# A change to a kernel

A Trainium2 kernel in raw Bass. Each change is traced through the code before it is run; then its result is given, and at the end why.

## The inputs

From the reference program:

~~~python
D_MODEL = 1024
BATCH = 1
SEQ = 256
DEPTH = 2
D_MIX = 2 * D_MODEL
SSD_WIDTH = D_MIX // 2
SSD_HEAD_DIM = 64
SSD_HEADS = SSD_WIDTH // SSD_HEAD_DIM
SSD_GROUPS = 2
SSD_STATE = 64
SSD_CONV = 4
SSD_CHUNK = 128
D_XBC = SSD_WIDTH + 2 * SSD_GROUPS * SSD_STATE
D_SSD_IN = SSD_WIDTH + D_XBC + SSD_HEADS
MLSTM_WIDTH = D_MIX // 4
MLSTM_HEAD_DIM = 128
MLSTM_HEADS = MLSTM_WIDTH // MLSTM_HEAD_DIM
MLSTM_CONV = 4
MLSTM_CHUNK = 128
D_MLSTM_IN = 2 * MLSTM_WIDTH + 2 * MLSTM_HEADS
RWKV_WIDTH = D_MIX // 4
RWKV_HEAD_DIM = 64
RWKV_HEADS = RWKV_WIDTH // RWKV_HEAD_DIM
RWKV_DECAY_RANK = 64
RWKV_AAA_RANK = 64
RWKV_GATE_RANK = 128
D_RWKV_IN = 3 * RWKV_WIDTH + RWKV_DECAY_RANK + RWKV_AAA_RANK + RWKV_GATE_RANK
D_IN = D_SSD_IN + D_MLSTM_IN + D_RWKV_IN
D_FF = 2816
FFN_HALF = 0.5
EPS = 1e-6
RWKV_GN_EPS = 64e-5
_first_inputs = first_inputs
_narrow_inputs = first_inputs
DEPTH_2 = 1
ATTN_WIDTH = D_MODEL // 2
CONV_WIDTH = D_MODEL - ATTN_WIDTH
HEAD_DIM = 64
CONV_K = 3
def setup_inputs(seed=0):
    out = dict(first_inputs(seed))
    for name, value in second_inputs(seed + 1).items():
        if name != "x":
            out[name + "_2"] = value
    return out
def setup_inputs(seed=0):
    import zlib
    import numpy as np
    out = dict(_drawn_inputs(seed))
    spreads = {}
    factors = {}
    for name, (base, spread) in spreads.items():
        noise = np.random.default_rng([zlib.crc32(name.encode()), seed]).standard_normal(out[name].shape)
        drawn = base * np.exp(spread * noise) if base else spread * noise
        out[name] = jnp.asarray(drawn.astype(out[name].dtype))
    for name, factor in factors.items():
        out[name] = (out[name] * factor).astype(out[name].dtype)
    return out
~~~

## The kernel

This version passes the check below. Parts that the changes do not touch are left out, as marked.

~~~python
from contextlib import ExitStack
import numpy as np
import concourse.bass as bass
from concourse import mybir
F32 = mybir.dt.float32
I32 = mybir.dt.int32
F32R = mybir.dt.float32r
ALU = mybir.AluOpType
ACT = mybir.ActivationFunctionType
AX = mybir.AxisListType
T = 256
D = 1024
KT = D // 128
FF = 2816
NF = FF // 128
DEPTH = 2
SLOT = 2048
NSLOT = 3
AHEAD = 3
EARLY = 7
NEG = -1.0e30
EPS = 1e-6
GN_EPS = 64e-5
LOGW = float(-np.exp(-0.5))
def columns(spec):
    at, out = 0, {}
    for name, n in spec:
        out[name] = at
        at += n
    return out, at
LAYER_SPEC = [
    ("wq", 512), ("wk", 512), ("wv", 512), ("lora", 512), ("gup", 512), ("wdf", 512), ("wig", 512),
    ("n1", 8), ("nm", 8), ("n2", 8), ("sw", 40), ("mw", 16), ("sb", 10), ("mb", 4),
    ("sn", 8), ("sd", 8), ("mn", 4), ("mu", 14), ("w0", 4), ("a0", 4), ("kk", 4), ("ka", 4),
    ("rk", 4), ("lw", 4), ("lb", 4), ("zs", 1), ("zb", 1), ("ib", 1), ("al", 1),
]
LC, LN = columns(LAYER_SPEC)
SECOND_SPEC = [
    ("c", 8), ("bada", 48), ("gm", 8), ("cw", 12), ("cb", 4), ("gao", 4), ("gco", 4), ("gf", 8),
    ("fw", 132), ("fb", 44), ("gfin", 8), ("fn", 8),
]
SC, SN = columns(SECOND_SPEC)
CONST_SPEC = [
    ("id", 128), ("ones", 128), ("bones", 128), ("cen", 128), ("b2", 2), ("m0", 128), ("gs", 128), ("gi", 256),
    ("lm", 7 * 128), ("al", 384),
]
CC, CN = columns(CONST_SPEC)
# ... lines 48 to 54 stand in the diff
    out = []
    def ffn(f, gu, dn, l):
        for j in range(NF):
            out.append((gu, l, ("pair", j)))
            if f < 4 and j in ADA_UP:
# ... lines 60 to 67 stand in the diff
        out.extend(("w_in", l, ("two", n)) for n in range(20))
        out.extend(("w_out", l, ("deep", n)) for n in range(KT))
        ffn(2 * l + 1, "ffn2_w_gate_up", "ffn2_w_down", l)
    out.extend(("w_in_2", 0, ("two", n)) for n in IN2_ORDER)
    out.extend(("w_out_2", 0, ("two", n)) for n in range(4))
    ffn(4, "w_up_2", "w_down_2", 0)
    return out
SSD_X, SSD_DT, ML0, ML_IF, RW0 = 1024, 2304, 2320, 3344, 3352
IN_TILES = ([RW0 + 128 * i for i in range(14)] + [ML0 + 128 * i for i in range(4)] + [2048, 2176]
            + [SSD_X + 128 * i for i in range(8)] + [ML0 + 512 + 128 * i for i in range(4)] + [128 * i for i in range(8)])
class Signal:
    known = False
    def __init__(self, sem):
        self.sem, self.n, self.at = sem, 0, {}
    def up(self, *event):
        self.n += 1
        if event:
            self.at[event] = self.n
        return self.sem, 1
    def on(self, *event):
        return self.sem, self.at[event] if Signal.known else 1
    def last(self):
        return self.sem, self.n
    def clear(self):
        self.n, self.at = 0, {}
class Blank:
    def wait_ge(self, sem, n):
        return self
    def then_inc(self, sem, n):
        return self
    def matmul(self, *a, **k):
        return self
    def transpose(self, *a, **k):
        return self
    def activation(self, *a, **k):
        return self
    def tensor_tensor(self, *a, **k):
        return self
    def tensor_scalar(self, *a, **k):
        return self
    def scalar_tensor_tensor(self, *a, **k):
        return self
    def tensor_tensor_scan(self, *a, **k):
        return self
    def tensor_reduce(self, *a, **k):
        return self
    def tensor_copy(self, *a, **k):
        return self
    def reciprocal(self, *a, **k):
        return self
    def memset(self, *a, **k):
        return self
    def dma_start(self, *a, **k):
        return self
class Issue:
    def __init__(self, engine):
        self.do, self.passed = engine, {}
    def wait_ge(self, sem, n):
        if n > self.passed.get(id(sem), 0):
            self.passed[id(sem)] = n
            self.do.wait_ge(sem, n)
def in_turns(steps, turns, needs):
    done, out = dict.fromkeys(steps, 0), []
    while any(done[s] < steps[s] for s in steps):
        before = len(out)
        for s in turns:
            if done[s] < steps[s] and needs(s, done[s], done):
                out.append(s)
# ... lines 136 to 171 left out
def second_order_of(steps):
    attends = [f"att{j}" for j in range(4)]
    turns = ["proj", "conv", "att0", "att1", "proj", "att2", "att3", "norm0", "first", "norm1"]
    def needs(s, k, done):
        if s == "conv":
            return done["proj"] >= min(2 * in2_at(5, k) + 4, steps["proj"])
        if s in attends:
            j = attends.index(s)
# ... lines 180 to 190 left out
def hybrid_kernel(nc, xin, wst, lp, sp2, cst, out):
    ctx = ExitStack()
    with ctx:
# ... lines 194 to 198 left out
        def sig(name):
            signals.append(Signal(sem(name)))
# ... lines 201 to 203 left out
        f_pe, f_act, f_dve, f_pool = sig("f_pe"), sig("f_act"), sig("f_dve"), sig("f_pool")
# ... lines 205 to 216 left out
        s_slot = [sem(f"s_slot{i}") for i in range(NSLOT)]
        bank = [ctx.enter_context(nc.psum_tensor(f"bank{i}", [128, 512], F32)) for i in range(8)]
        ring = sb("ring", [128, NSLOT, SLOT])
# ... lines 220 to 231 left out
        MOD = sb("MOD", [128, 72])
# ... lines 233 to 294 left out
        sh1, sc1, gt1, sh2, sc2, gt2 = (MOD[:, 8 * i:8 * i + 8] for i in range(6))
        g1, g2 = MOD[:, 56:64], MOD[:, 64:72]
# ... lines 297 to 301 left out
        for q, i in enumerate(splits):
            if plan[i][0] == "w_out" and plan[i][2][1] == 0:
                first_of = q
            slot.append((q - first_of) % AHEAD)
# ... lines 306 to 314 left out
        def used(q):
# ... lines 316 to 323 left out
            return q_pe.on("tile", 2 * IN2_ORDER.index(what[1]) + 1) if name == "w_in_2" else b_pe.on("out", 2 * what[1] + 1)
# ... lines 325 to 340 left out
        def landed(i):
            return s_slot[i % NSLOT], 16 * (i // NSLOT + 1)
        def freed(i):
# ... lines 344 to 346 left out
            return f_pool.on("ada", what[1] // 6, what[1] % 6) if name == "w_ada_2" else p_pe.on("tile", l, 2 * what[1] + 1)
        def in_turn(q, free):
            return q < len(splits) and (free or plan[splits[q]][0] != "w_out" or plan[splits[q - AHEAD]][0] == "w_out")
        def act_high(e, q, free=False):
# ... lines 351 to 356 left out
            e.do.activation(WH[:, slot[q], 0:n], ring[:, i % NSLOT, 0:n], ACT.Copy).then_inc(*w_act.up("high", q))
        def low_part(e, signal, q):
            n, i = width(q), splits[q]
            e.wait_ge(*w_act.on("high", q))
            e.do.tensor_tensor(WL[:, slot[q], 0:n], ring[:, i % NSLOT, 0:n], WH[:, slot[q], 0:n].bitcast(F32),
# ... lines 362 to 373 left out
        def dve_rsqrt(e, signal, src, n, scale, bias, at, event, floor=False):
            v, y, t = (SM[:, at + i * n:at + i * n + n] for i in range(3))
            e.do.tensor_scalar(v, src, scale, bias, ALU.mult, ALU.max if floor else ALU.add).then_inc(*signal.up(*event, "read"))
# ... lines 377 to 394 left out
        def pe_rows(e, signal, event, o, cols):
            for n in range(cols.shape[1]):
                m = e.do.matmul(o[:, n * 128:n * 128 + 128], cols[:, n:n + 1].to_broadcast([128, 128]), ident, start=True, stop=True)
# ... lines 398 to 409 left out
        def act_begin(e):
            for half in range(2):
                at = slice(1024 * half, 1024 * half + 1024)
                e.wait_ge(*landed(0))
                e.do.activation(WH[:, 0, at], ring[:, 0, at], ACT.Copy).then_inc(*w_act.up("high", 0, half))
                e.wait_ge(s_x, 32)
                e.wait_ge(s_v, 16)
                for n in range(4 * half, 4 * half + 4):
                    e.do.activation(XNH[:, n, 0:T], X[:, n, :], ACT.Copy, scale=lpc("n1", n)).then_inc(*in_act.up("xnh", n))
# ... lines 419 to 424 left out
        def dve_begin(e):
            for half in range(2):
                at = slice(1024 * half, 1024 * half + 1024)
                e.wait_ge(*w_act.on("high", 0, half))
                e.do.tensor_tensor(WL[:, 0, at], ring[:, 0, at], WH[:, 0, at].bitcast(F32), ALU.subtract).then_inc(
# ... lines 430 to 455 left out
            e.do.memset(SM[:, 187:188], 0.5 * LOGW).then_inc(*in_pool.up())
            e.do.memset(BEGINS[:, :], 1.0).then_inc(*in_pool.up())
            e.wait_ge(*in_pool.last())
            e.do.memset(BEGINS.rearrange("p (c t) -> p c t", c=4)[:, :, 0:1], 0.0).then_inc(*in_pool.up("begins"))
        def sums_on(f):
            if f == 0:
                return in_pool.on("sum", KT - 2), in_act.on("sq", KT - 1)
            return o_pool.on("sum", f // 2, KT - 2) if f in (1, 3) else f_pool.on("sum", f - 1, KT - 2), (
                o_act.on("sq", f // 2, KT - 1) if f in (1, 3) else f_act.on("sq", f - 1, KT - 1))
        def x_low_on(f, k):
            if f == 0:
                return in_dve.on("xnl", k)
            if f == 4:
                return (b_pool if k % 2 else b_dve).on("xnl2", k)
            return o_dve.on("xnl", f // 2, k) if f in (1, 3) else f_dve.on("xnl", f - 1, k)
        def pe_ffn(e, f):
            gu, dn, l = ffn_names(f)
            for j in range(NF):
                q, b = turn_of(gu, l, ("pair", j)), bank[j % 6]
                if f + j:
                    e.wait_ge(*low_on(q))
                if j >= 6:
                    e.wait_ge(*(f_act.on("taken", f, j - 6) if f == 4 else f_dve.on("taken", f, j - 6)))
                elif f in (1, 3):
                    e.wait_ge(*o_dve.on("add", f // 2, j))
                elif f == 2:
                    e.wait_ge(*f_dve.on("add", f - 1, j))
                elif f == 4:
                    e.wait_ge(*b_dve.on("add", j + 6 if j < 2 else j))
                for h in range(2):
                    for k in range(KT):
                        if j + h == 0:
                            e.wait_ge(*x_low_on(f, k))
                            if f == 0:
                                e.wait_ge(*(w_dve.on("first half") if k < 4 else low_on(q)))
                        at = k * 256 + h * 128
                        m = three(e, b[:, h * T:h * T + T], q, slice(at, at + 128), XNH[:, k, 0:T], XNL[:, k, 0:T], k == 0, k == KT - 1)
                m.then_inc(*f_pe.up("gu", f, j))
                if f < 4 and j in ADA_UP:
                    pe_ada(e, f, ADA_UP.index(j))
                if f < 4 and j == root_at(f):
                    e.wait_ge(*sums_on(f)[0])
                    e.wait_ge(*sums_on(f)[1])
                    e.wait_ge(s_c, 16)
                    if f == 2:
                        e.wait_ge(*f_dve.on("add", f - 1, 6))
                    pe_rstd_sums(e, f_pe, ("sums", f), bank[6], [(ACC[:, :], SQ[:, 1, :])])
                if f < 4 and j == root_at(f) + 1:
                    e.wait_ge(*f_dve.on("rstd", f))
                    if f == 2:
                        e.wait_ge(*f_dve.on("add", f - 1, 7))
                    pe_rows(e, f_pe, ("rows", f), bank[7], row)
            for n in range(KT):
                b = bank[n]
                last = 18 + n if n < 4 else 12 + n
                if n < 6:
                    e.wait_ge(*(f_act.on("taken", f, last) if f == 4 else f_dve.on("taken", f, last)))
                elif n == 7 and f < 4:
                    e.wait_ge(*f_dve.on("ada", f))
                for h in range(2):
                    q = turn_of(dn, l, ("rows", n, h))
                    e.wait_ge(*low_on(q))
                    for k in range(11):
                        kk = 11 * h + k
                        if n == 0:
# ... lines 521 to 530 stand in the diff
            m.then_inc(*f_pe.up("ada", f, n))
        def dve_ada(e, f):
# ... lines 533 to 548 stand in the diff
            e.wait_ge(*f_pool.last())
            e.do.tensor_tensor(AD[:, n % 2, :], wt[:, 0:256], wt[:, 256:512], ALU.add).then_inc(*f_pool.up("ada", f, n))
        def next_scale(f, n):
            return gf1[:, n:n + 1] if f == 3 else lpc("n1" if f == 1 else "nm", n)
        def act_hidden(e, f, j):
            e.wait_ge(*f_dve.on("h", f, j))
            e.do.activation(HH[:, j, :], HT[:, j % 3, :], ACT.Copy).then_inc(*f_act.up("hh", f, j))
        def act_ffn(e, f):
# ... lines 557 to 564 stand in the diff
                if f == 4:
                    if j >= 2:
                        e.wait_ge(*f_dve.on("conv", j - 2))
                    else:
                        e.wait_ge(*f_dve.on("pads"))
                    e.wait_ge(*f_pe.on("gu", f, j))
                    b = bank[j % 6]
                    e.do.activation(FP[:, 2 * (j % 2):2 * (j % 2) + 2, 2:T + 2], b[:, :].rearrange("p (a t) -> p a t", a=2),
                                    ACT.Copy).then_inc(*f_act.up())
                    if j >= 2:
                        e.wait_ge(*f_dve.on("h", f, j - 2))
                    e.do.activation(FA[:, j % 2, :], b[:, T:2 * T], ACT.Identity, scale=spc("fw", 110 + j), bias=spc("fb", 22 + j)).then_inc(*f_act.up())
                    if j >= 3:
                        e.wait_ge(*f_pool.on("hl", f, j - 3))
                    e.do.activation(HT[:, j % 3, :], b[:, 0:T], ACT.Identity, scale=spc("fw", 88 + j), bias=spc("fb", j)).then_inc(*f_act.up("taken", f, j))
                if f == 3 and j == 8:
                    e.wait_ge(*m_dve.on("scales"))
                    e.do.activation(XNH[:, :, T:T + 2], sh1.unsqueeze(2).to_broadcast([128, KT, 2]), ACT.Copy).then_inc(*m_act.up("sh1"))
                if f < 4 and j <= root_at(f):
                    continue
                if f < 4 and j == root_at(f) + 1:
                    for i in range(j - 1):
                        act_tanh(e, f, i)
                act_late(e, f, j)
            act_tanh(e, f, NF - 1)
            act_hidden(e, f, NF - 2)
            act_hidden(e, f, NF - 1)
            for n in range(KT):
                for h in range(2):
                    if h == 1:
                        src = X2 if f == 4 else X
                        e.wait_ge(*f_dve.on("add", f, n))
                        if n >= 2:
                            e.wait_ge(*f_pool.on("sum", f, n - 2))
                        e.do.activation(SQ[:, n % 2, :], src[:, n, :], ACT.Square).then_inc(*f_act.up("sq", f, n))
                        if f == 3:
                            if n >= 2:
                                e.wait_ge(*f_pool.on("sum2", n - 2))
                            e.do.activation(FA[:, n % 2, :], X[:, n, :], ACT.Square, scale=spc("fn", n)).then_inc(*f_act.up("sq2", n))
                        if f < 4:
                            if f == 1:
                                e.wait_ge(*landed_lp(1))
                            e.do.activation(XNH[:, n, 0:T], X[:, n, :], ACT.Copy, scale=next_scale(f, n)).then_inc(*f_act.up("xnh", f, n))
                    q = turn_of(dn, l, ("rows", n, h)) + AHEAD
                    act_high(e, q)
        def act_late(e, f, j):
            if j >= 1:
                act_tanh(e, f, j - 1)
            if j >= 2:
                act_hidden(e, f, j - 2)
        def root_at(f):
            return 0 if f else 1
        def act_tanh(e, f, j):
            if f == 4:
                e.wait_ge(*f_dve.on("conv_g", j))
                e.do.activation(FA[:, 2 + j % 2, :], FA[:, j % 2, :], ACT.Tanh).then_inc(*f_act.up("tanh", f, j))
            else:
                e.wait_ge(*f_dve.on("taken", f, j))
                e.do.activation(GT[:, j % 2, :], TT2[:, j % 3, :], ACT.Tanh, scale=0.5).then_inc(*f_act.up("tanh", f, j))
        def dve_taken(e, f, j):
            g, hs, b = TT2[:, j % 3, :], HT[:, j % 3, :], bank[j % 6]
            e.wait_ge(*f_pe.on("gu", f, j))
            e.wait_ge(*f_act.on("rstd", f))
            if j >= 3:
                e.wait_ge(*f_pool.on("hl", f, j - 3))
            e.do.tensor_tensor(g, b[:, 0:T], ACC[:, :], ALU.mult).then_inc(*f_dve.up())
            e.do.tensor_tensor(hs, b[:, T:2 * T], ACC[:, :], ALU.mult).then_inc(*f_dve.up("taken", f, j))
        def dve_gated(e, f, j):
            g, hs = (FA[:, j % 2, :] if f == 4 else TT2[:, j % 3, :]), HT[:, j % 3, :]
            u = FA[:, 2 + j % 2, :] if f == 4 else GT[:, j % 2, :]
            e.wait_ge(*f_act.on("tanh", f, j))
            e.do.scalar_tensor_tensor(g, u, 1.0, g, ALU.add, ALU.mult).then_inc(*f_dve.up())
            e.wait_ge(*f_dve.last())
            if f == 4:
                e.do.tensor_tensor(hs, hs, g, ALU.mult).then_inc(*f_dve.up("h", f, j))
            else:
                e.do.scalar_tensor_tensor(hs, g, 0.5, hs, ALU.mult, ALU.mult).then_inc(*f_dve.up("h", f, j))
        def dve_conv(e, j):
            q = FP[:, 2 * (j % 2):2 * (j % 2) + 2, :]
            e.wait_ge(*f_act.on("taken", 4, j))
            for d, ch, a, event in ((FA[:, j % 2, :], 22 + j, 1, "conv_g"), (HT[:, j % 3, :], j, 0, "conv")):
                e.do.scalar_tensor_tensor(d, q[:, a, 0:T], spc("fw", ch), d, ALU.mult, ALU.add).then_inc(*f_dve.up())
                e.wait_ge(*f_dve.last())
                e.do.scalar_tensor_tensor(d, q[:, a, 1:T + 1], spc("fw", 44 + ch), d, ALU.mult, ALU.add).then_inc(*f_dve.up(event, j))
        def dve_ffn(e, f):
            gu, dn, l = ffn_names(f)
            if f == 4:
                e.wait_ge(*b_act.on("xnh2", 0))
                e.do.memset(FP[:, :, 0:2], 0.0).then_inc(*f_dve.up("pads"))
# ... lines 654 to 660 stand in the diff
                if f < 4 and j == root_at(f):
                    e.wait_ge(*f_pe.on("sums", f))
                    dve_rsqrt(e, f_dve, bank[6][:, 0:2], 2, 1.0 / D, EPS, 0, ("rstd", f))
                    continue
                if f < 4 and j == root_at(f) + 1:
                    for i in range(j):
                        dve_taken(e, f, i)
                        if i:
                            dve_gated(e, f, i - 1)
                if f < 4:
                    dve_taken(e, f, j)
                else:
                    dve_conv(e, j)
                if f == 3 and j == 8:
                    e.wait_ge(*m_act.on("sh1"))
                    e.do.tensor_tensor(XNL[:, :, T:T + 2], sh1.unsqueeze(2).to_broadcast([128, KT, 2]), XNH[:, :, T:T + 2].bitcast(F32), ALU.subtract).then_inc(*m_dve.up("sh1"))
                if j >= 1:
                    dve_gated(e, f, j - 1)
            dve_gated(e, f, NF - 1)
            for n in range(KT):
                for h in range(2):
                    if h == 1:
                        e.wait_ge(*f_pe.on("dn", f, n, 1))
                        if f == 4:
                            e.do.scalar_tensor_tensor(X2[:, n, :], bank[n][:, 0:T], gt2[:, n:n + 1], X2[:, n, :], ALU.mult,
                                                   ALU.add).then_inc(*f_dve.up("add", f, n))
                        else:
                            e.do.scalar_tensor_tensor(X[:, n, :], bank[n][:, 0:T], 0.5, X[:, n, :], ALU.mult,
                                                   ALU.add).then_inc(*f_dve.up("add", f, n))
                        if f < 4:
                            e.wait_ge(*f_act.on("xnh", f, n))
                            e.do.scalar_tensor_tensor(XNL[:, n, 0:T], X[:, n, :], next_scale(f, n), XNH[:, n, 0:T].bitcast(F32),
# ... lines 693 to 699 stand in the diff
            e.do.tensor_tensor(HL[:, j, :], HT[:, j % 3, :], HH[:, j, :].bitcast(F32), ALU.subtract).then_inc(*f_pool.up("hl", f, j))
        def pool_ffn(e, f):
            gu, dn, l = ffn_names(f)
            for j in range(NF):
                pool_low_part(e, turn_of(gu, l, ("pair", j)) + AHEAD)
                if f < 4 and j + 3 in ADA_UP:
                    pool_ada(e, f, ADA_UP.index(j + 3))
                if j >= 2:
# ... lines 708 to 715 stand in the diff
                if f == 3:
                    e.wait_ge(*f_act.on("sq2", n))
                    if n == 0:
                        e.do.tensor_copy(FA[:, 2, :], FA[:, 0, :]).then_inc(*f_pool.up("sum2", n))
# ... lines 720 to 727 stand in the diff
        def landed_lp(l):
            return s_lp, 16 * (l + 1)
        def tiles(i, n):
            return BIG[:, i * T:(i + n) * T].rearrange("p (n t) -> p n t", t=T)
        def late(i):
            return LATE[:, i * T:(i + 4) * T].rearrange("p (n t) -> p n t", t=T)
        def fl(x):
            return x.rearrange("p n t -> p (n t)")
        def h2(x):
            return x.rearrange("p (h t) -> p h t", h=2)
        us, r_, k_, v_ = tiles(0, 14), tiles(0, 4), tiles(4, 4), tiles(8, 4)
        lw, cu, aa, kn = (late(4 * i) for i in range(4))
        p64 = slice(0, 64)
        rate, mst, scl, w0h, a0h, oka, mid, gf1, m2 = (KP[:, a:b] for a, b in (
            (0, 1), (1, 2), (2, 14), (14, 18), (18, 22), (22, 26), (26, 42), (42, 50), (50, 54)))
        def conved(ch):
            return XC[:, ch, :] if ch < 8 else BC[:, ch - 8, :] if ch < 10 else XC[:, ch - 2, :]
        def tile_bank(i):
            return bank[2 + i % 4] if i < 14 else bank[i % 2]
        def is_conv(i):
            return 14 <= i < 28
        def is_gate(i):
            return 28 <= i < 40
        def gate(i):
            return i - 20 if i < 32 else i - 32
        def channel(i):
            return i - 4 if i < 18 else i - 10 if i < 20 else i - 20
        def taps(i):
            ch = channel(i)
            return ("sw", ch, "sb", 10) if ch < 10 else ("mw", ch - 10, "mb", 4)
        def padded(i):
            return XM[:, i - 14, :] if i < 18 else XP[:, i % 3, :]
        def split_at(i):
            return i % 2 == 1 and i // 2 < EARLY - AHEAD
        def pe_proj(e, l):
            f = 2 * l
            for i in range(43):
                n, s, b = i // 2, i % 2, tile_bank(i)
                for half in range(2):
                    if i < 40 and half == 0:
                        if i < 4:
                            e.wait_ge(*f_dve.on("add", f, 2 + i))
                        elif i < 14:
                            e.wait_ge(*p_dve.on("first", l, i - 4))
                        elif i < 16:
                            e.wait_ge(*p_act.on("rstd", l))
                        else:
                            e.wait_ge(*p_act.on("first", l, i - 2))
                        if n < EARLY:
                            e.wait_ge(*low_on(turn_of("w_in", l, ("two", n))))
                        else:
                            e.wait_ge(*landed(place["w_in", l, ("two", n)]))
                            e.wait_ge(*p_dve.on("normed", l, 4))
                    if i < 40:
                        for kt in range(4 * half, 4 * half + 4):
                            at = slice(kt * 256 + s * 128, kt * 256 + s * 128 + 128)
                            if n < EARLY:
                                if i == 0:
                                    e.wait_ge(*f_dve.on("xnl", f, kt))
                                m = three(e, b[:, 0:T], turn_of("w_in", l, ("two", n)), at, XNH[:, kt, 0:T], XNL[:, kt, 0:T], kt == 0, kt == KT - 1)
                            else:
                                wt = ring[:, place["w_in", l, ("two", n)] % NSLOT, :]
                                m = e.do.matmul(b[:, 0:T], wt[:, at], XN[:, kt, :], start=kt == 0, stop=kt == KT - 1)
                        if half:
                            m.then_inc(*p_pe.up("tile", l, i))
                    if half and i == 0:
                        e.wait_ge(*f_pool.on("sum", f, KT - 2))
                        e.wait_ge(*f_act.on("sq", f, KT - 1))
                        e.wait_ge(*f_dve.on("add", f, 0))
                        pe_rstd_sums(e, p_pe, ("sums", l), bank[0], [(ACC[:, :], SQ[:, 1, :])])
                    if half and i == 2:
                        e.wait_ge(*p_dve.on("rstd", l))
# ... lines 800 to 802 left out
        def act_proj(e, l):
            for i in range(43):
                yield
                if split_at(i):
                    act_high(e, turn_of("w_in", l, ("two", i // 2)) + AHEAD)
                if i == 2:
                    e.wait_ge(*p_pe.on("rows", l))
                    e.do.activation(ACC[:, :], bank[1][:, 0:T], ACT.Copy).then_inc(*p_act.up("rstd", l))
# ... lines 811 to 819 left out
                if is_conv(i):
# ... lines 821 to 827 left out
                    e.do.activation(conved(channel(i)), tile_bank(i)[:, 0:T], ACT.Identity, scale=lpc(wn, 3 * nt + wb), bias=lpc(bn, wb)).then_inc(
                        *p_act.up("first", l, i))
                if is_gate(i):
                    e.do.activation(Y[:, gate(i), :], tile_bank(i)[:, 0:T], ACT.Copy, scale=0.5).then_inc(*p_act.up())
                    e.wait_ge(*p_dve.on("fourth" if i < 31 else "second", l, i - 3))
                    e.do.activation(TT2[:, i % 3, :], tile_bank(i)[:, 0:T], ACT.Tanh, scale=0.5).then_inc(*p_act.up("first", l, i))
                yield
        def act_own(e, l, i):
            e.wait_ge(*p_dve.on("first", l, i))
            e.do.activation(us[:, i, :], UP[:, i % 3, 1:T + 1], ACT.Copy, scale=own[:, i:i + 1]).then_inc(*p_act.up("own", l, i))
        def dve_first(e, l, i):
            e.wait_ge(*p_pe.on("tile", l, i))
            e.wait_ge(*p_act.on("rstd", l))
# ... lines 841 to 872 left out
        def dve_proj(e, l):
            for i in range(43):
                yield
                if split_at(i):
                    dve_low(e, turn_of("w_in", l, ("two", i // 2)) + AHEAD)
                if i == 0:
                    e.wait_ge(*p_pe.on("sums", l))
                    dve_rsqrt(e, p_dve, bank[0][:, 0:2], 2, 1.0 / D, EPS, 0, ("rstd", l))
# ... lines 881 to 900 left out
        def pool_proj(e, l):
            for step in range(86):
                i, odd = step // 2, step % 2
                if odd and split_at(i):
                    pool_low_part(e, turn_of("w_in", l, ("two", i // 2)) + AHEAD)
# ... lines 906 to 908 left out
        up = UP[:, :, :].rearrange("p n t -> p (n t)")
# ... lines 910 to 917 left out
        def pe_scan(e, l):
# ... lines 919 to 935 left out
            e.do.matmul(b[:, 384:448], cum[:, 127:128].to_broadcast([64, 128]), ident[0:64, 0:64], start=True, stop=True)
            e.do.matmul(b[:, 448:512], mst[p64, :].to_broadcast([64, 128]), ident[0:64, 0:64], start=True, stop=True).then_inc(
                *s_pe.up("cols", l))
            yield
            for h in range(4):
# ... lines 941 to 954 left out
                sel = ident[:, 32 + h:33 + h].to_broadcast([128, 128])
# ... lines 956 to 960 left out
                e.wait_ge(*s_dve.on("wt", l, h))
# ... lines 962 to 977 left out
                e.do.matmul(b[:, 384:512], nst.to_broadcast([128, 128]), qw, start=False, stop=True).then_inc(*s_pe.up("out", l, h))
# ... lines 979 to 989 left out
            for i in range(2):
                e.wait_ge(*(s_dve.on("normed", l, 1) if i else s_dve.on("rstd", l)))
                pe_rows(e, s_pe, ("rstd rows", l, i), b, SM[:, 112 + 4 * i:116 + 4 * i])
            yield
        def act_scan(e, l):
# ... lines 995 to 1000 left out
            e.do.activation(ex, ab, ACT.Exp, scale=-1.0).then_inc(*s_act.up())
# ... lines 1002 to 1008 left out
            for h in range(4):
# ... lines 1010 to 1016 left out
                e.do.activation(mk, b[:, T:2 * T], ACT.Copy, scale=float(128 ** -0.5)).then_inc(*s_act.up("qk", l, h))
                e.wait_ge(*s_pe.on("kv", l, h))
                e.do.activation(kt0, b[:, 0:128], ACT.Copy, scale=float(128 ** -0.5)).then_inc(*s_act.up())
# ... lines 1020 to 1026 left out
                e.wait_ge(*s_dve.on("wt", l, h))
# ... lines 1028 to 1048 left out
        def dve_scan(e, l):
# ... lines 1050 to 1098 left out
            for h in range(4):
# ... lines 1100 to 1102 left out
                for c in range(2):
                    e.do.scalar_tensor_tensor(wT[:, c, :], b[:, c * 128:c * 128 + 128], colv(c, 2)[:, 32 + h:33 + h], m0, ALU.add,
                                              ALU.min).then_inc(*s_dve.up("wt", l, h))
# ... lines 1106 to 1132 left out
            dve_rsqrt(e, s_dve, b[:, 0:8], 8, 1.0 / 128, EPS, 104, ("rstd", l))
            yield
            for h in range(4):
                o = Y[:, 8 + h, :]
                e.wait_ge(*s_pe.on("rstd rows", l, h // 2))
# ... lines 1138 to 1213 left out
        def act_rwkv(e, l):
# ... lines 1215 to 1217 left out
            e.do.activation(gl, gl, ACT.Tanh, scale=0.5).then_inc(*r_act.up())
            e.wait_ge(*r_act.last())
            e.do.activation(gl, gl, ACT.Identity, scale=0.5, bias=halves).then_inc(*r_act.up("gl", l))
            e.wait_ge(*r_dve.on("a0h", l))
            for j in range(4):
                e.wait_ge(*r_pe.on("lora", l, j))
                e.do.activation(lw[:, j, :], bank[2 + j][:, 0:T], ACT.Tanh, scale=0.5, bias=w0h[:, j:j + 1]).then_inc(*r_act.up())
                e.do.activation(aa[:, j, :], bank[2 + j][:, T:2 * T], ACT.Tanh, scale=0.5, bias=a0h[:, j:j + 1]).then_inc(*r_act.up("lora", l, j))
                e.wait_ge(*r_act.last())
                e.do.activation(lw[:, j, :], lw[:, j, :], ACT.Identity, scale=0.5 * LOGW, bias=rates).then_inc(*r_act.up("rate", l, j))
# ... lines 1228 to 1232 left out
            for j in range(4):
                e.do.activation(sq_[:, j * T:j * T + T], k_[:, j, :], ACT.Square, scale=lpc("kk", j)).then_inc(*r_act.up("sq", l, j))
            e.do.activation(fl(aa), fl(aa), ACT.Identity, scale=0.5, bias=halves).then_inc(*r_act.up("aa", l))
            yield
            for j in range(4):
                e.do.activation(kn[:, j, :], k_[:, j, :], ACT.Copy, scale=lpc("kk", j)).then_inc(*r_act.up("kn", l, j))
            yield
            for j in range(4):
                e.wait_ge(*r_pe.on("keys", l))
                e.wait_ge(*r_act.last())
                e.do.activation(sq_[:, j * T:j * T + T], aa[:, j, :], ACT.Identity, scale=lpc("ka", j), bias=oka[:, j:j + 1]).then_inc(
# ... lines 1244 to 1249 left out
            for j in range(4):
# ... lines 1251 to 1253 left out
                e.do.activation(cu[:, j, :], cu[:, j, :], ACT.Exp, scale=-1.0).then_inc(*r_act.up("cu", l, j))
            yield
        def dve_rwkv(e, l):
# ... lines 1257 to 1269 left out
            e.do.tensor_copy(rx_.rearrange("p (n d) -> p n d", d=64), rn.unsqueeze(2).to_broadcast([128, 16, 64])).then_inc(*r_dve.up("rx", l))
# ... lines 1271 to 1290 left out
            for j in range(4):
# ... lines 1292 to 1294 left out
                e.do.tensor_tensor(c4, c4, mid[:, 4 * j:4 * j + 4].unsqueeze(2).to_broadcast([128, 4, 64]), ALU.subtract).then_inc(*r_dve.up())
# ... lines 1296 to 1311 left out
        def level(i):
            return K64[:, 1 + i, :].unsqueeze(1).to_broadcast([128, 4, 64])
        def c4(x):
            return x.rearrange("p (c t) -> p c t", c=4)
        eye4 = i64.unsqueeze(1).to_broadcast([128, 4, 64])
# ... lines 1317 to 1401 left out
        def act_lane(e, l, j):
# ... lines 1403 to 1419 left out
            for c in range(4):
                e.wait_ge(*pe.on("R", l, c))
                e.do.activation(RH, b[:, 0:64], ACT.Copy, scale=-1.0).then_inc(*act.up("R", l, c))
# ... lines 1423 to 1430 left out
        def dve_lane(e, l, j):
# ... lines 1432 to 1435 left out
            e.do.tensor_tensor(c4(XT), c4(b[:, 256:512]), lt0.unsqueeze(1).to_broadcast([128, 4, 64]), ALU.mult).then_inc(*dve.up())
# ... lines 1437 to 1452 left out
            masks = K64[:, 7:9, :].unsqueeze(2).to_broadcast([128, 2, 4, 64])
# ... lines 1454 to 1456 left out
            e.do.tensor_tensor(gb[:, 2, :, :], c4(b[:, 0:256]), K64[:, 8, :].unsqueeze(1).to_broadcast([128, 4, 64]), ALU.mult).then_inc(*dve.up("G", l, 1))
# ... lines 1458 to 1511 left out
        def dve_fin(e, l):
# ... lines 1513 to 1521 left out
            e.do.tensor_copy(frx.rearrange("p (n d) -> p n d", d=64), rn.unsqueeze(2).to_broadcast([128, 16, 64])).then_inc(*r_dve.up("heads rx", l))
# ... lines 1523 to 1544 left out
        def pe_ssd(e, l):
# ... lines 1546 to 1558 left out
            for c in range(2):
# ... lines 1560 to 1578 left out
                for i in range(4):
# ... lines 1580 to 1583 left out
                    for n in range(4):
                        h = 8 * (n // 2) + 2 * i + n % 2
                        m = e.do.matmul(b[:, n * 128:n * 128 + 128], ident[:, h:h + 1].to_broadcast([128, 128]), cum2[:, s:s + 128],
# ... lines 1587 to 1611 left out
            e.wait_ge(*d_dve.on("rstd", l))
            pe_rows(e, d_pe, ("rstd rows", l), b, SM[:, 132:136])
# ... lines 1614 to 1655 left out
        def dve_ssd(e, l):
# ... lines 1657 to 1662 left out
            for c in range(2):
                s = c * 128
                for hf in range(2):
                    e.wait_ge(*d_pe.on("xt", l, c, hf))
                    e.do.tensor_tensor(xd[:, 512 * hf:512 * hf + 512].rearrange("p (h d) -> p h d", h=8), b[:, :].rearrange("p (h d) -> p h d", h=8),
                                       colv(c, 1)[:, 8 * hf:8 * hf + 8].unsqueeze(2).to_broadcast([128, 8, 64]), ALU.mult).then_inc(
                                           *d_dve.up("xd", l, c, hf))
                    yield
                if c == 0:
                    e.wait_ge(*d_act.on("dte", l))
                    e.wait_ge(*d_dve.last())
                    e.do.tensor_tensor(xe.rearrange("p (h d) -> p h d", h=16), xd.rearrange("p (h d) -> p h d", h=16),
                                       dte.unsqueeze(2).to_broadcast([128, 16, 64]), ALU.mult).then_inc(*d_dve.up("xe", l))
# ... lines 1676 to 1680 left out
                for i in range(4):
# ... lines 1682 to 1689 left out
                    e.do.tensor_tensor(m4, m4, cb[:, 2 * c:2 * c + 2, :].unsqueeze(2).to_broadcast([128, 2, 2, 128]), ALU.mult).then_inc(
                        *d_dve.up("m4", l, c, i))
                    if c:
                        e.wait_ge(*d_act.on("ce", l, i))
                        for g in range(2):
                            pg, n = slice(64 * g, 64 * g + 64), 2 * (i % 2)
                            ce = ces[g][pg, n:n + 2, :]
                            e.do.tensor_tensor(ce, ce, Cf[pg, 128:256].unsqueeze(1).to_broadcast([64, 2, 128]), ALU.mult).then_inc(*d_dve.up("m4", l, c, i))
# ... lines 1698 to 1711 left out
            dve_rsqrt(e, d_dve, b[:, 0:4], 4, 1.0 / 512, EPS, 128, ("rstd", l))
            yield
            e.wait_ge(*d_pe.on("rstd rows", l))
# ... lines 1715 to 1741 left out
        def dve_ahead(e, l):
            for n in range(3):
                if n == 0:
                    for j in range(4):
                        e.wait_ge(*l_pe[j].on("Y", l, 3))
                    e.wait_ge(*s_pe.on("rstd rows", l, 1))
# ... lines 1748 to 1777 left out
        def act_out(e, l):
            for n in range(KT):
# ... lines 1780 to 1783 left out
                e.do.activation(XNH[:, n, 0:T], X[:, n, :], ACT.Copy, scale=lpc("n2", n)).then_inc(*o_act.up("xnh", l, n))
# ... lines 1785 to 1798 left out
        def dve_condition(e):
            e.wait_ge(s_sp, 16)
            e.do.tensor_copy(MOD[:, 56:64], SP2[:, SC["c"]:SC["c"] + 8]).then_inc(*m_dve.up("c"))
            e.wait_ge(*m_act.on("tanh"))
            e.do.tensor_scalar(MOD[:, 56:64], MOD[:, 56:64], 0.5, None, ALU.mult).then_inc(*m_dve.up())
            e.wait_ge(*m_dve.last())
            e.do.scalar_tensor_tensor(MOD[:, 48:56], MOD[:, 48:56], 1.0, MOD[:, 56:64], ALU.add, ALU.mult).then_inc(*m_dve.up("mod"))
        def act_condition(e):
            e.wait_ge(*m_dve.on("c"))
            e.do.activation(MOD[:, 48:56], MOD[:, 56:64], ACT.Tanh, scale=0.5).then_inc(*m_act.up("tanh"))
        def dve_scales(e):
            e.wait_ge(*f_dve.on("ada", 2))
# ... lines 1811 to 1829 left out
        def pe_project2(e):
            for i in range(24):
                n, d, j, b = tile2(i)
                q, s = turn_of("w_in_2", 0, ("two", n)), i % 2
# ... lines 1834 to 1847 left out
                if i == 0:
                    e.wait_ge(*f_pool.on("sum", 3, KT - 2))
                    e.wait_ge(*f_act.on("sq", 3, KT - 1))
                    e.wait_ge(*f_pool.on("sum2", KT - 2))
                    e.wait_ge(*f_act.on("sq2", KT - 1))
                    e.wait_ge(*f_dve.on("add", 3, 6))
                    pe_rstd_sums(e, b_pe, ("sums",), bank[6], [(ACC[:, :], SQ[:, 1, :]), (FA[:, 2, :], FA[:, 1, :])])
                if i == 2:
                    e.wait_ge(*b_dve.on("rstd"))
# ... lines 1857 to 1859 left out
        def pe_values(e, j):
            e.wait_ge(*dest_on(2, j))
            e.wait_ge(*(q_act.on("values", j - 1) if j else b_dve.on("rstd")))
# ... lines 1863 to 1865 left out
        def act_project2(e):
            for i in range(24):
                n, d, j, b = tile2(i)
                yield
                if i == 2:
                    e.wait_ge(*b_pe.on("rows"))
                    e.do.activation(ACC[:, :], bank[7][:, T:2 * T], ACT.Copy).then_inc(*b_act.up("rstd"))
# ... lines 1873 to 1875 left out
                if i % 2:
                    act_high(e, turn_of("w_in_2", 0, ("two", n)) + AHEAD)
# ... lines 1878 to 1884 left out
        def act_bias2(e, i):
# ... lines 1886 to 1889 left out
            e.do.activation(bias, b[:, T:T + 1], ACT.Copy, scale=f).then_inc(*q_act.up())
            e.wait_ge(*q_act.last())
            e.do.activation(o[:, j, :], o[:, j, :], ACT.Identity, bias=bias).then_inc(*q_act.up("tile", i))
        def dve_project2(e):
            b = bank[6]
            for i in range(24):
                yield
                if i == 0:
# ... lines 1898 to 1903 left out
                    dve_rsqrt(e, b_dve, m2, 4, 1.0, 0.0, 152, ("rstd",))
                if i == 2:
                    e.wait_ge(*f_dve.on("ada", 3))
# ... lines 1907 to 1913 left out
                if i >= 2 and i % 2 == 0:
                    dve_low(e, turn_of("w_in_2", 0, ("two", IN2_ORDER[i // 2 - 1])) + AHEAD)
                if i == 23:
                    dve_tile2(e, 23)
                    dve_low(e, turn_of("w_in_2", 0, ("two", IN2_ORDER[11])) + AHEAD)
                yield
        def dve_tile2(e, i):
# ... lines 1921 to 1923 left out
            e.wait_ge(*b_act.on("rstd"))
# ... lines 1925 to 2015 left out
        def pe_norm2(e, i):
# ... lines 2017 to 2027 left out
            e.wait_ge(*n_dve[i].on("rstd"))
# ... lines 2029 to 2047 left out
        def dve_norm2(e, i, gn):
            yield
            e.wait_ge(*n_pe[i].on("sums"))
            dve_rsqrt(e, n_dve[i], bank[6 + i][:, 0:2], 2, 1.0 / 512, EPS, 140 + 6 * i, ("rstd",))
# ... lines 2052 to 2065 left out
        def pe_out2_part(e, m, k0, k1):
            q = turn_of("w_out_2", 0, ("two", m // 2))
# ... lines 2068 to 2074 left out
        def pe_out2_first(e):
            for m in range(6):
                if m % 2 == 0:
                    e.wait_ge(*low_on(turn_of("w_out_2", 0, ("two", m // 2))))
# ... lines 2079 to 2081 left out
        def pe_out2(e):
            for m in range(KT):
                if m == 6:
                    e.wait_ge(*low_on(turn_of("w_out_2", 0, ("two", 3))))
# ... lines 2086 to 2088 left out
        def act_out2(e):
            for m in range(KT):
# ... lines 2091 to 2094 left out
                if m in (1, 3):
                    act_high(e, turn_of("w_out_2", 0, ("two", m // 2)) + AHEAD)
        def dve_out2(e):
            for m in range(KT):
# ... lines 2099 to 2101 left out
                if m in (1, 3):
                    dve_low(e, turn_of("w_out_2", 0, ("two", m // 2)) + AHEAD)
# ... lines 2104 to 2107 left out
        def pe_norm_x2(e, name):
# ... lines 2109 to 2111 left out
            else:
                e.wait_ge(*f_pool.on("sum", 4, KT - 2))
                e.wait_ge(*f_act.on("sq", 4, KT - 1))
            pe_rstd_sums(e, b_pe, ("sums", name), bank[6], [(ACC[:, :], SQ[:, 1, :])])
            e.wait_ge(*b_dve.on("rstd", name))
            pe_rows(e, b_pe, ("rows", name), bank[7], SM[:, 162:164])
        def dve_norm_mid(e):
            e.wait_ge(*b_pe.on("sums", "mid"))
            dve_rsqrt(e, b_dve, bank[6][:, 0:2], 2, 1.0 / D, EPS, 160, ("rstd", "mid"))
# ... lines 2121 to 2126 left out
            for n in (2, 3):
                dve_low(e, turn_of("w_out_2", 0, ("two", n)) + AHEAD)
# ... lines 2129 to 2132 left out
        def act_norm_mid(e):
# ... lines 2134 to 2138 left out
            for n in (2, 3):
                act_high(e, turn_of("w_out_2", 0, ("two", n)) + AHEAD)
# ... lines 2141 to 2144 left out
        def dve_norm_end(e):
            e.wait_ge(*b_pe.on("sums", "end"))
            dve_rsqrt(e, b_dve, bank[6][:, 0:2], 2, 1.0 / D, EPS, 160, ("rstd", "end"))
# ... lines 2148 to 2178 left out
        orders = [None] * (DEPTH + 1)
# ... lines 2180 to 2232 left out
        def sync(e):
# ... lines 2234 to 2237 left out
            for i in range(len(plan)):
                if i == NSLOT:
# ... lines 2240 to 2248 left out
                if i >= NSLOT:
                    e.wait_ge(*freed(i - NSLOT))
                n = 11 * 128 if plan[i][2][0] == "rows" else SLOT
                e.do.dma_start(ring[:, i % NSLOT, 0:n], wst[i, :, 0:n]).then_inc(s_slot[i % NSLOT], 16)
# ... lines 2253 to 2369 left out
    def put(name, v, at=0):
# ... lines 2371 to 2406 left out
~~~

## The check

Each version is built for the chip and then run in the instruction-level simulator with its race detector on. The run must end, and the outputs must be finite and agree with the reference within bounds. A version can fail by a data race, a semaphore race, a deadlock, NaN or inf, wrong values, a read of memory that it has not written, or a refusal by the build. The simulator fills memory that was never written with NaN and refuses most reads of bytes that still belong to an earlier tile.

## Change 1, to the kernel above

~~~diff
--- before.py
+++ after.py
@@ -48,7 +48,7 @@
 IN2_ORDER = [0, 2, 1, 3, 4, 5, 6, 8, 10, 7, 9, 11]
 def in2_at(d, j):
     return 2 * IN2_ORDER.index(2 * d + j // 2) + j % 2
-ADA_UP, ADA_DOWN = (8, 14, 20), (1, 3, 5)
+ADA_UP = (5, 8, 11, 14, 17, 20)
 def in_parts(name, what):
     return name != "w_ada_2" and not (name == "w_in" and what[1] >= EARLY)
 def blocks():
@@ -60,8 +60,6 @@
                 out.append(("w_ada_2", 0, ("two", 6 * f + ADA_UP.index(j))))
         for n in range(KT):
             out.append((dn, l, ("rows", n, 0)))
-            if f < 4 and n in ADA_DOWN:
-                out.append(("w_ada_2", 0, ("two", 6 * f + 3 + ADA_DOWN.index(n))))
             out.append((dn, l, ("rows", n, 1)))
     for l in range(DEPTH):
         ffn(2 * l, "ffn1_w_gate_up", "ffn1_w_down", l)
@@ -521,10 +519,9 @@
                             e.wait_ge(*f_pool.on("hl", f, kk))
                         m = three(e, b[:, 0:T], q, slice(k * 128, k * 128 + 128), HH[:, kk, :], HL[:, kk, :], kk == 0, kk == NF - 1)
                     m.then_inc(*f_pe.up("dn", f, n, h))
-                if f < 4 and n in ADA_DOWN:
-                    pe_ada(e, f, 3 + ADA_DOWN.index(n))
         def pe_ada(e, f, n):
             e.wait_ge(*f_pool.on("ada", f, n))
+            e.wait_ge(*f_act.on("rstd", f))
             for s in range(2):
                 at = 256 + 2 * n + s
                 m = e.do.matmul(bank[7][:, at:at + 1], AD[:, n % 2, 128 * s:128 * s + 128], ones[:, 0:1], start=True, stop=True)
@@ -533,16 +530,22 @@
             e.wait_ge(*f_pe.on("ada", f, 5))
             at = SC["bada"] + 12 * f
             e.do.tensor_tensor(MOD[:, 12 * f:12 * f + 12], bank[7][:, 256:268], SP2[:, at:at + 12], ALU.add).then_inc(*f_dve.up("ada", f))
-        def pool_ada(e, f, n):
+        def ada_block(f, n):
             at = place["w_ada_2", 0, ("two", 6 * f + n)]
-            wt = ring[:, at % NSLOT, :]
+            return at, ring[:, at % NSLOT, :]
+        def act_ada(e, f, n):
+            at, wt = ada_block(f, n)
             e.wait_ge(*landed(at))
             e.wait_ge(*m_dve.on("mod"))
-            for p in range(4):
-                q = wt.rearrange("p (k n) -> p k n", k=KT)[:, 2 * p:2 * p + 2, :]
-                e.do.tensor_tensor(q, q, MOD[:, 48 + 2 * p:50 + 2 * p].unsqueeze(2).to_broadcast([128, 2, 256]), ALU.mult).then_inc(*f_pool.up())
+            for k in range(KT):
+                q = wt[:, 256 * k:256 * k + 256]
+                e.do.activation(q, q, ACT.Copy, scale=MOD[:, 48 + k:49 + k]).then_inc(*f_act.up("ada", f, n))
+        def pool_ada(e, f, n):
+            at, wt = ada_block(f, n)
+            e.wait_ge(*f_act.on("ada", f, n))
             for p in range(1, 4):
-                e.wait_ge(*f_pool.last())
+                if p > 1:
+                    e.wait_ge(*f_pool.last())
                 e.do.tensor_tensor(wt[:, 0:512], wt[:, 0:512], wt[:, 512 * p:512 * p + 512], ALU.add).then_inc(*f_pool.up())
             if n >= 2:
                 e.wait_ge(*f_pe.on("ada", f, n - 2))
@@ -557,8 +560,10 @@
             gu, dn, l = ffn_names(f)
             for j in range(NF):
                 act_high(e, turn_of(gu, l, ("pair", j)) + AHEAD)
-                if f == 0 and j == 3:
+                if f == 0 and j == 1:
                     act_condition(e)
+                if f < 4 and j + 3 in ADA_UP:
+                    act_ada(e, f, ADA_UP.index(j + 3))
                 if f < 4 and j == root_at(f) + 1:
                     e.wait_ge(*f_pe.on("rows", f))
                     e.do.activation(ACC[:, :], bank[7][:, 0:T], ACT.Copy).then_inc(*f_act.up("rstd", f))
@@ -654,7 +659,7 @@
                 e.wait_ge(*f_dve.last())
             for j in range(NF):
                 dve_low(e, turn_of(gu, l, ("pair", j)) + AHEAD)
-                if f == 0 and j == 3:
+                if f == 0 and j == 1:
                     dve_condition(e)
                 if f < 4 and j < root_at(f):
                     continue
@@ -693,7 +698,7 @@
                                                    ALU.mult, ALU.subtract).then_inc(*f_dve.up("xnl", f, n))
                     q = turn_of(dn, l, ("rows", n, h)) + AHEAD
                     dve_low(e, q)
-                if n == 6 and f < 4:
+                if n == 0 and f < 4:
                     dve_ada(e, f)
         def pool_hidden(e, f, j):
             e.wait_ge(*f_act.on("hh", f, j))
@@ -708,8 +713,6 @@
                     pool_hidden(e, f, j - 2)
             pool_hidden(e, f, NF - 2)
             pool_hidden(e, f, NF - 1)
-            if f < 4:
-                pool_ada(e, f, 3)
             for n in range(KT):
                 e.wait_ge(*f_act.on("sq", f, n))
                 pool_sum(e, f_pool, n, ("sum", f, n))
@@ -720,8 +723,6 @@
                     elif n < KT - 1:
                         e.wait_ge(*f_pool.last())
                         e.do.tensor_tensor(FA[:, 2, :], FA[:, 2, :], FA[:, n % 2, :], ALU.add).then_inc(*f_pool.up("sum2", n))
-                if f < 4 and n in (0, 2):
-                    pool_ada(e, f, 4 + n // 2)
                 for h in range(2):
                     q = turn_of(dn, l, ("rows", n, h)) + AHEAD
                     pool_low_part(e, q)
~~~

### Trace

1. The diff, hunk by hunk.
- `ADA_UP` becomes (5, 8, 11, 14, 17, 20), and `ADA_DOWN` goes.
- `blocks()` emits no `w_ada_2` block between the down rows.
- `pe_ffn` loses its down-phase `pe_ada`. `pe_ada` (bank 7, columns 256 to 267) gains `f_act.on("rstd", f)`.
- The scaling of the ring block by MOD[48:56] moves from Pool to a new `act_ada`. Pool waits for it and keeps the sums into `AD`.
- `act_condition` and `dve_condition` move from j=3 to j=1. `act_ada` is called at j+3 in `ADA_UP`.
- `dve_ada` moves from after n=6 to after n=0.
- `pool_ffn` loses three calls.

2. Block list. For f=0 the plan starts pair 0..5, ada 0, pair 6, 7, 8, ada 1. Six indices per f times four gives 24 blocks, numbers 6f+0..6f+5, as before (three plus three). `freed` uses `what[1] // 6, what[1] % 6`, which names ("ada", f, n) for n 0..5. `in_parts` keeps these blocks out of `splits`, so turns and WH/WL slots are unchanged. Only ring positions move, and the printed users reach them through `place`. Counts agree.

3. Does the reading order match the ring order? ACT at j does `act_high` of pair j+3, then `act_ada` for j+3: j=2 gives pair 5, ada 0; j=5 gives pair 8, ada 1; j=17 gives pair 20, ada 5. At j=19 the high part is rows (0,0). That is plan order, and Pool follows the same order with `pool_low_part` then `pool_ada`.

4. Can ACT block on `landed(at)`? Ada 0 is index 6, in ring slot 0, and needs block 3 (pair 3) freed. Its low part comes from DVE at j=0, before anything depends on ACT at j=2. Ada 1 is index 10 and needs index 7, pair 6, whose low parts come at j=3. Pool at j=3 then runs hidden(1), which needs hh(1), issued by ACT at j=3. In general, ada at j+3 needs pair j+1, lowered at iteration j-2. The last one, at j=17, needs pair 18, lowered at j=15. No cycle.

5. The ring block's writers and readers. ACT does eight `activation(q, q, ACT.Copy, scale=MOD[:, 48 + k:49 + k])` on columns 256k..256k+255, k=0..7, disjoint and covering 2048. Old Pool code used a (k n) view with the same k, so k=7 still meets MOD[55]. A [128,1] scale with Copy is legal on ScalarE; `lpc("n1", n)` has that form. `up("ada", f, n)` runs eight times under one key, so `on` returns the eighth count, and Pool waits for all eight.

6. Pool's dropped wait: at p=1 the add reads columns 0:512 and 512:1024, both written by ACT and covered by `f_act.on("ada", f, n)`. At p=2 and p=3 `f_pool.last()` orders the in-place 0:512 sum, and another `last()` precedes the write of `AD`. The Trainium skill's GPSIMD page warns that consecutive Pool instructions do not order the cores; the semaphore waits cover the real dependencies here.

7. Slot reuse and semaphore count: the next DMA into the slot waits for `f_pool` ada n, which follows Pool's reads, which follow ACT's writes, which follow ACT's wait on `s_slot`. Thus the next +16 cannot come before that wait has passed. Closed by `freed(i - NSLOT)`.

8. `AD[:, n % 2]`: Pool at n=2 (j=8) waits for PE ada 0, issued at PE j=5. PE ada 0 needs Pool j=2. Pool n=5 (j=17) waits for PE ada 3 at PE j=14, whose data came from Pool j=11. For a new f, n=0 follows ACT's wait for a later use of WH by PE, and the tensor-engine page gives PE matmuls program-order completion. No stale overwrite. AD's declaration is left out, so an alias cannot be judged.

9. Bank 7 in the up phase. `pe_rows` writes columns 0:256 at j=2 (f=0) or j=1; ACT copies them to `ACC`. `pe_ada` now starts at PE j=5, close enough that PE writing could meet ACT reading the same bank. The Trainium skill's PSUM page calls that a collision even at disjoint columns. The added `e.wait_ge(*f_act.on("rstd", f))` closes it. ACT reaches rstd at j=2 after `act_high` (needs gu 2), `act_ada` and the rows, none of which needs PE ada 0. The two columns per n are single matmuls with start=True; the zero region clears bits only, so earlier columns 256.. keep their data.

10. Bank 7 at `dve_ada`. It now runs after n=0, waiting for PE ada 5, issued at PE j=20, already before down n=0. The waiting PE work after it is banks 0 to 6; bank 7 is written at n=7, guarded by `f_dve.on("ada", f)`. No other printed access touches bank 7 in that span. MOD[12f:12f+12] ends at 48 for f=3, so the scale columns 48:56 are untouched.

11. The condition at j=1, f=0. DVE: low(pair 4), copy c, wait tanh. ACT: high(pair 4), which needs PE gu 1, then wait c, tanh. PE gu 1 needs only low parts prepared ahead. DVE then finishes "mod", continues to `f_pe` sums, and writes rstd, which PE rows at j=2 need. ACT at j=2 waits "mod", already ahead of that. Could `s_sp` be late? Its DMA is in left-out lines of `sync`. Blocks up to index 7 are issuable from lows done through turn 4, so an issue near `i == NSLOT` is satisfied; a much later place is not shown.

12. f=3, j=8: ACT does `act_ada` n=2 then waits `scales`. MOD[48:56] must survive `dve_scales`; its body is partly left out, but the earlier Pool code read these columns even in the down phase of f=3, later than the new last read at j=17, so the shift is towards safety.

13. Removed down calls: PE, Pool and the block list all lose the same three. `dve_ada` waits on ada 5, which it now finds from j=20. Down-phase `act_high` order remains rows (n,0), (n,1).

14. Weighing. The riskiest new access is PE's ada matmul into bank 7 at j=5 beside ACT's read, closed by the new rstd wait; next is Pool reading ACT's scaled block, closed by the eighth count. The residual doubt is the place of the `sp2` load. The printed lines give no fault, so a pass is forecast.

Verdict before the run: it passes the check (chance of passing: 88 in 100).

### Result

The version passed the check.

## Why change 1 passed

A near version failed with a data race:

~~~text
PsumBankConflict: PSUM bank conflict (core 0): PE WRITE(bank7) and the earlier Activation READ(bank7) both use PSUM bank 7, partitions 0-31, and nothing orders them: the earlier instruction is Activation instruction #33 and engine PE is only synchronized with Activation instructions through #32.
Prior Instruction I-14333 : ACT Activation wait:S[f_pe]>=5 out=[dt.float32@ACC_set:[[256, 128], [1, 256]]] in=[dt.float32@bank7_set:[[512, 128], [1, 256]], 0, 1, 0] func=ActivationFunctionType.Copy  update:S[f_act]++1
[cut]
~~~

From that version to this one:

~~~diff
--- before.py
+++ after.py
@@ -522,4 +522,5 @@
         def pe_ada(e, f, n):
             e.wait_ge(*f_pool.on("ada", f, n))
+            e.wait_ge(*f_act.on("rstd", f))
             for s in range(2):
                 at = 256 + 2 * n + s
~~~

The weak place is bank 7 in the up phase of f=0. `pe_rows` writes columns 0 to 255 and ACT copies them into `ACC`. `pe_ada` then writes columns 256 to 267 of the same bank, now from j=5. PE's only other guard, `f_pool.on("ada", f, n)`, goes back through Pool to `f_act.on("ada", f, n)`, the last of the eight scalings. For f=0, `act_ada` runs at j=2 before the copy in the same iteration (`root_at(f) + 1` is 2), so that chain says nothing about the copy. For f of 1 to 3 the copy is at j=1, ahead of `act_ada`, and the chain covers it.

The near version lacks only `e.wait_ge(*f_act.on("rstd", f))`. Its message names a PE write of bank 7, ACT instruction #33 reading 256 columns of bank7 into ACC with `S[f_pe]>=5`, and PE synchronized through #32. Instruction #32 is likely the eighth scaling; five `f_pe` steps fit gu 0, gu 1, sums, gu 2 and rows. The added wait puts the copy before the first ada matmul. The rule is by bank and 32-partition quadrant, not column, and stands in both the message and the PSUM page of the Trainium skill.

On a chip. No chip run of this version is shown, and a pass in the simulator leaves that open.

The trace in hindsight. The forecast was right. Step 9 decided it: it named the shared bank 7, the ACT copy and the added wait. It does not say that only f=0 depends on the wait, since there the copy follows `act_ada` on ACT. Recounted: blocks 6 and 10 for ada 0 and 1, 24 blocks in all, Pool calls at j=8 and j=17, eight scalings per block. Step 11 left the place of the `sp2` load open, and step 8 the memory of `AD`; both rested on left-out lines, as did part of step 12 on `dve_scales`. The pass settles these for the checker: no deadlock, race or wrong value arose.

To carry over. When a matmul into a PSUM bank is moved earlier, list each other engine's access to that bank at any column, and check that PE's waits reach past that very instruction in the other engine's order, first trip included. A semaphore chain that ends one instruction before the read does not cover it.
